# Conditioned transformer block with mLSTM attention, gated convolution and squared-ReLU MLP

A Trainium2 kernel in Tile, and a series of changes to it. Each change is traced through the code, then its result is given.

The kernel computes one block for 512 tokens with 256 context tokens: modulated normalisation, four mLSTM heads, a gated 31-tap convolution branch, and a squared-ReLU MLP with a final norm. Large matmuls split each fp32 operand into `hi` and `lo` F32R parts, and `mm3` issues three products into PSUM banks of tags "a" and "b", four slots each. Convolution tiles are produced by `glu_steps` within and between the heads; their statistics wait in `queue` as `lnstat` calls, which `pump` runs and which store each tile to `cdr` in DRAM. In the second half `cv`, `hmT` and `h2T` take turns in the one slot of tag "big", and `mod()` fills `modc` one column at a time for `row` to turn into broadcast rows. Tracked reads and writes of tiles, slot releases, and explicit `tc.issue_after` edges order the engines.

## The inputs

The reference program's inputs, by name, type and shape:

~~~text
x: float32 [1, 512, 1024]
c: float32 [1, 1024]
ctx: float32 [1, 256, 1024]
c_ctx: float32 [1024]
w_mod: float32 [1, 1024, 6144]
b_mod: float32 [1, 6144]
norm1_g: float32 [1, 1024]
w_in: float32 [1, 1024, 12304]
mlstm_gate_b: float32 [1, 16]
qk_conv_w: float32 [1, 5, 4096]
conv_dw_w: float32 [1, 31, 1024]
conv_ln_g: float32 [1, 1024]
conv_ln_b: float32 [1, 1024]
w_conv_out: float32 [1, 1024, 1024]
mlstm_norm_g: float32 [1, 2048]
w_mlstm_out: float32 [1, 2048, 1024]
w_out: float32 [1, 1024, 1024]
norm2_g: float32 [1, 1024]
w_ff1: float32 [1, 1024, 4096]
w_ff2: float32 [1, 4096, 1024]
final_g: float32 [1024]
~~~

## The kernel

This version passes the check below. Parts that the changes do not touch are left out, as marked.

~~~python
from collections import deque
from contextlib import ExitStack
import concourse.bass as bass
from concourse import mybir
from concourse._compat import with_exitstack
from concourse.masks import make_identity
F32 = mybir.dt.float32
F32R = mybir.dt.float32r
AF = mybir.ActivationFunctionType
ALU = mybir.AluOpType
P = 128
D = 1024
KT = D // P
T = 512
C = 256
TOK = C + T
NT = T // P
H = 4
HD = 512
FF = 4096
NFF = FF // P
NS = 6
NX = 5
NE = 2
NWM = 4
LOWP = 800
EPS = 1e-6
NEG = -1e30
KS = HD ** -0.5
O_BM = 0
O_G1 = O_BM + 48
O_G2 = O_G1 + KT
O_LG = O_G2 + KT
O_LB = O_LG + KT
O_MG = O_LB + KT
O_GB = O_MG + 16
O_QK = O_GB + 1
O_DW = O_QK + 32 * 5
NCOL = O_DW + KT * 31
@with_exitstack
def block(ctx, tc, a, out):
    nc = tc.nc
    mm = nc.tensor.matmul
    cst = ctx.enter_context(tc.tile_pool(name="cst", bufs=1))
    wp = ctx.enter_context(tc.tile_pool(name="wp", bufs=4))
    hp = ctx.enter_context(tc.tile_pool(name="hp", bufs=8))
    dr = ctx.enter_context(tc.tile_pool(name="dr", bufs=1, space=bass.MemoryType.DRAM))
    col = cst.tile([P, NCOL], F32, name="col")
    ident = cst.tile([P, P], F32, name="ident")
    make_identity(nc, ident)
    ones = cst.tile([P, P], F32, name="ones")
    nc.gpsimd.memset(ones, 1.0)
    nhalf = cst.tile([P, 8], F32, name="nhalf")
    nc.gpsimd.memset(nhalf, -0.5)
    epsc = cst.tile([P, 1], F32, name="epsc")
    nc.gpsimd.memset(epsc, EPS)
    modc = cst.tile([P, 6, KT], F32, name="modc")
    affc = cst.tile([P, KT], F32, name="affc")
    zm = cst.tile([P, 8, 64], F32, name="zm")
    lns = [cst.tile([P, T], F32, name=f"lns{i}") for i in range(2)]
    def ccol(o, n=1):
        return col[:, o:o + n]
    def rstd_(dst, ms, n):
        nc.gpsimd.tensor_scalar(out=dst, in0=ms, scalar1=1.0, scalar2=EPS, op0=ALU.mult, op1=ALU.add)
        nc.gpsimd.tensor_tensor(out=dst, in0=dst, in1=nhalf[:, :n], op=ALU.pow)
    def rstd2(sq):
        nc.gpsimd.tensor_scalar(out=sq[:, 2:3], in0=sq[:, 0:1], scalar1=sq[:, 1:2], scalar2=EPS, op0=ALU.add, op1=ALU.add)
        nc.gpsimd.tensor_tensor(out=sq[:, 3:4], in0=sq[:, 2:3], in1=nhalf[:, :1], op=ALU.pow)
    def wraw(nm="wraw"):
        return wp.tile([P, D], F32, tag="wraw", name=nm, bufs=3)
    wlast = [None]
    mlast = [None]
    def wpiece(src, shape, scale=None, pin=lambda e, f: f()):
        k, n = shape
        raw = wraw()
        hi = wp.tile([P, D], F32R, tag="whi", name="whi")
        lo = wp.tile([P, D], F32R, tag="wlo", name="wlo")
# ... lines 78 to 85 left out
    def mm3(dst, l, r, start, stop):
        mm(dst, lhsT=l[0], rhs=r[0], start=start, stop=False)
        mm(dst, lhsT=l[0], rhs=r[1], start=False, stop=False)
        mlast[0] = mm(dst, lhsT=l[1], rhs=r[0], start=False, stop=stop)
    def split(hi, lo, src):
        nc.scalar.copy(out=hi, in_=src)
        return nc.vector.tensor_tensor(out=lo, in0=src, in1=hi.bitcast(F32), op=ALU.subtract)
    hT = [hp.tile([P, 2, TOK], F32R, tag="h", name=f"hT{k}") for k in range(KT)]
    def hsl(k, lo_, n):
        return hT[k][:, 0, lo_:lo_ + n], hT[k][:, 1, lo_:lo_ + n]
    def projT(dst, w, base, width):
        o = 0
        while o < width:
            n = min(512, width - o)
            for k in range(KT):
                mm3(dst[:, o:o + n], (w[0][:, k, :], w[1][:, k, :]), hsl(k, base + o, n), k == 0, k == KT - 1)
            o += n
    def projN(dsts, w, kp, base):
        for t, dst in enumerate(dsts):
            for kk in range(2):
                k = 2 * kp + kk
                mm3(dst, hsl(k, base + t * P, P), (w[0][:, kk, :], w[1][:, kk, :]), k == 0, k == KT - 1)
    cdr = dr.tile([KT, P, T], F32, name="cdr")
    hd = dr.tile([16, P, T], F32, name="hd")
    Hd = dr.tile([64, TOK], F32, name="Hd")
    sd = dr.tile([NS + NX + NE, P, T], F32, name="sd")
    queue = deque()
    def pump(n):
        while n > 0 and queue:
            queue.popleft()()
            n -= 1
    with ExitStack() as hs:
        hq2 = hs.enter_context(tc.tile_pool(name="hq2", bufs=2))
        hqa = hs.enter_context(tc.tile_pool(name="hqa", bufs=1))
        hq = hs.enter_context(tc.tile_pool(name="hq", bufs=1))
        p0s = ExitStack()
        p0 = p0s.enter_context(tc.tile_pool(name="p0", bufs=1))
        p0b = p0s.enter_context(tc.tile_pool(name="p0b", bufs=2))
        ps = ctx.enter_context(tc.tile_pool(name="ps", bufs=4, space=bass.MemoryType.PSUM))
        def bank(nm):
            return ps.tile([P, 512], F32, tag="b", name=nm, bufs=4)
        def bank_a(nm):
            return ps.tile([P, 512], F32, tag="a", name=nm, bufs=4)
        def crow(src, nm):
            r_ = p0.tile([P, D], F32, name=nm)
            nc.sync.dma_start(out=r_[0:1, :], in_=src)
            for n in range(2):
                nn = slice(n * 512, (n + 1) * 512)
                pc = bank("pcr")
                mm(pc, lhsT=ones[0:1, :], rhs=r_[0:1, nn], start=True, stop=True)
                slu = nc.scalar.activation(out=r_[:, nn], in_=pc, func=AF.Silu)
            return r_, slu
        pins = {}
        def pin(e, f):
            if e in pins:
                with tc.issue_after(pins[e].ins):
                    pins[e] = f()
            else:
                pins[e] = f()
            return pins[e]
        cL, pins["act"] = crow(a["c"][0:1, :], "cL")
        ssq = p0.tile([P, 6], F32, name="ssq")
        rs = p0.tile([P, 6], F32, name="rs")
        def xload(t):
            xt = p0.tile([P, D], F32, name=f"xt{t}")
            src = a["ctx"][t * P:(t + 1) * P, :] if t < 2 else a["x"][(t - 2) * P:(t - 1) * P, :]
            nc.sync.dma_start(out=xt, in_=src)
            return xt
        def xstat(t, xt, dve=False):
            junk = p0.tile([P, D], F32, tag=f"jnk{int(dve)}", name="junk")
            acc = ssq[:, t:t + 1]
            if dve:
                pin("dve", lambda: nc.vector.scalar_tensor_tensor(out=junk, in0=xt, scalar=1.0 / D, in1=xt, op0=ALU.mult,
                                                                  op1=ALU.mult, accum_out=acc))
            else:
                pin("act", lambda: nc.scalar.activation(out=junk, in_=xt, func=AF.Square, scale=1.0 / 32.0, accum_out=acc))
            rstd_(rs[:, t:t + 1], ssq[:, t:t + 1], 1)
        def xscale(t, xt, n):
            return nc.vector.tensor_scalar(out=xt[:, :n], in0=xt[:, :n], scalar1=rs[:, t:t + 1], scalar2=None,
                                           op0=ALU.mult)
        m1 = p0.tile([P, 2, KT, 2], F32, name="m1")
        def modload(j, parts=(1, 0)):
            r = {}
            for s in parts:
                raw = p0.tile([P, D], F32, tag="wm", name="wm", bufs=NWM)
                nc.sync.dma_start(out=raw, in_=a["wmt"][s, j])
                r[s] = raw
            return r
        def moddot1(j, c, cv, raw, s):
            return nc.vector.scalar_tensor_tensor(out=raw, in0=raw, scalar=1.0, in1=cv, op0=ALU.mult, op1=ALU.mult,
                                                  accum_out=m1[:, c, j, s:s + 1])
        def moddot(j, c, cv, raws=None):
            raws = raws or modload(j)
            for s in (1, 0):
                moddot1(j, c, cv, raws[s], s)
            modaff(j, c)
        def modaff(j, c):
            for s in (1, 0):
                nc.vector.tensor_scalar(out=m1[:, c, j, s:s + 1], in0=m1[:, c, j, s:s + 1],
                                        scalar1=ccol(O_BM + s * KT + j), scalar2=None, op0=ALU.add)
            return nc.vector.tensor_scalar(out=m1[:, c, j, 1:2], in0=m1[:, c, j, 1:2], scalar1=1.0,
                                           scalar2=ccol(O_G1 + j), op0=ALU.add, op1=ALU.mult)
        def hmake(j, c, pt, tl, o, p=lambda e, f: f()):
            n = len(tl) * P
            for i, xt in enumerate(tl):
                p("pe", lambda: nc.tensor.transpose(pt[:, i * P:(i + 1) * P], xt[:, j * P:(j + 1) * P], ident))
            hf = p0b.tile([P, T], F32, tag="hf", name="hf")
            hi, lo = hT[j][:, 0, o:o + n], hT[j][:, 1, o:o + n]
            p("act", lambda: nc.scalar.activation(out=hf[:, :n], in_=pt[:, :n], func=AF.Identity,
                                                  scale=m1[:, c, j, 1:2], bias=m1[:, c, j, 0:1]))
            p("act", lambda: nc.scalar.copy(out=hi, in_=hf[:, :n]))
            p("dve", lambda: nc.vector.tensor_tensor(out=lo, in0=hf[:, :n], in1=hi.bitcast(F32), op=ALU.subtract))
# ... lines 198 to 207 left out
        pin("dve", lambda: modaff(0, 0))
        sacc = [(bank_a if i < 4 else bank)("sacc") for i in range(NS)]
        off = lambda e, f: f()
        def products(j, w, rng):
            for i in rng:
                mm3(sacc[i], (w[0][:, i, :], w[1][:, i, :]), hsl(j, C, T), j == 0, j == KT - 1)
            pins["pe"] = mlast[0]
        def xrest(t):
            x_ = xl[t][:, 3 * P:]
            pin("act", lambda: nc.scalar.activation(out=x_, in_=x_, func=AF.Copy, scale=rs[:, t + 2:t + 3]))
        wn = wpiece(a["was"][0], (NS, P), pin=pin)
        hmake(0, 0, bank("pt"), xl, C, pin)
        for j in range(KT):
            w = wn
            if j < KT - 1:
                wn = wpiece(a["was"][j + 1], (NS, P), pin=off if j else pin)
                moddot(j + 1, 0, cL)
            if j == 0:
# ... lines 226 to 228 left out
            if j < KT - 1:
                hmake(j + 1, 0, bank("pt"), xl, C, (lambda e, f: pin(e, f) if e == "pe" else f()) if j else pin)
            if j == 0:
                xrest(2)
                xrest(3)
            products(j, w, range(NS // 2, NS))
        xc = [xload(t) for t in range(2)]
        for t in range(2):
            junk = p0.tile([P, D], F32, tag="jnk0", name="junk")
            nc.scalar.activation(out=junk, in_=xc[t], func=AF.Square, scale=1.0 / 32.0, accum_out=ssq[:, t:t + 1])
            rstd_(rs[:, t:t + 1], ssq[:, t:t + 1], 1)
            xscale(t, xc[t], D)
        cC = p0.tile([P, D], F32, name="cC")
        nc.sync.dma_start(out=cC, in_=a["cc"][0:1, :].to_broadcast([P, D]))
        nc.scalar.activation(out=cC, in_=cC, func=AF.Silu)
        for i in range(NS):
            so = p0b.tile([P, T], F32, tag="hf", name="so")
            nc.scalar.activation(out=so, in_=sacc[i], func=AF.Sigmoid)
            nc.sync.dma_start(out=sd[i], in_=so)
        side = deque()
        def tick():
            if side:
                side.popleft()()
        def ctxpart(j):
            moddot(j, 1, cC)
            hmake(j, 1, bank("ptc"), xc, 0)
        for j in range(KT):
            side.append(lambda j=j: ctxpart(j))
        pools = {}
        def gates():
            with tc.tile_pool(name="p1", bufs=1) as p1:
# ... lines 260 to 263 left out
                msk = p1.tile([64, TOK], F32, name="msk")
                nc.sync.dma_start(out=msk, in_=a["msk"])
                one64 = p1.tile([64, TOK], F32, name="one64")
                nc.gpsimd.memset(one64, 1.0)
                Gs = p1.tile([P, TOK], F32, name="Gs")
                for r in range(4):
                    R = slice(32 * r, 32 * r + 32)
                    st = slice(None, None, -1) if r % 2 else slice(None)
                    gb = col[R, O_GB:O_GB + 1]
                    nc.scalar.activation(out=Gs[R, 0:C][:, st], in_=Gc[R, 0:C], func=AF.Identity, bias=gb)
                    nc.scalar.activation(out=Gs[R, C:TOK][:, st], in_=Gl[R, :], func=AF.Identity, bias=gb)
                zi = p1.tile([64, TOK], F32, name="zi")
                nc.scalar.copy(out=zi, in_=Gs[64:128, :])
                zf = Gs[0:64, :]
                L = p1.tile([64, TOK], F32, name="L")
# ... lines 279 to 282 left out
                LM = p1.tile([64, TOK], F32, name="LM")
                nc.vector.tensor_tensor(out=LM, in0=L, in1=msk, op=ALU.mult)
                Fr = p1.tile([64, TOK], F32, name="Fr")
                Qp = p1.tile([64, TOK + 2], F32, name="Qp")
                Mx = p1.tile([64, TOK], F32, name="Mx")
# ... lines 288 to 294 left out
                Hs = p1.tile([64, TOK], F32, name="Hs")
                Z = p1.tile([64, 2, T], F32, name="Z")
# ... lines 297 to 301 left out
                def finish():
                    pz = bank("pz")
                    for i in range(8):
                        nc.tensor.transpose(pz[:, i * 64:(i + 1) * 64], Z[:, i // 4, (i % 4) * P:(i % 4 + 1) * P],
                                            ident[0:64, 0:64])
                    nc.scalar.copy(out=zm.rearrange("p a b -> p (a b)"), in_=pz)
                return finish, p1
        def qk_tile(h, i, which, hi, lo):
            f = (16 if which == "k" else 0) + 4 * h + i
            w = wpiece(a["wqk"][f], (KT, P))
            raw = hq2.tile([P, 774], F32, tag="craw", name="craw")
            acc = hq2.tile([P, 770], F32, tag="cacc", name="cacc")
# ... lines 314 to 339 left out
        def glu_steps(j):
            up = hq2.tile([P, 8, 94], F32, tag="up", name="up")
            u = up[:, :, 15:79]
            def step(s):
# ... lines 344 to 347 left out
                if s:
                    nc.gpsimd.memset(up[:, :, 0:15], 0.0)
                    nc.gpsimd.memset(up[:, :, 79:94], 0.0)
                    nc.scalar.activation(out=u, in_=pv, func=AF.Sigmoid)
                else:
                    nc.vector.tensor_tensor(out=u, in0=pv, in1=u, op=ALU.mult)
                    conv31(j, up)
                tick()
            return [lambda: step(1), lambda: step(0)]
        def glu_tile(j):
            for st in glu_steps(j):
                st()
        def conv31(j, up):
            acc = hqa.tile([P, T], F32, tag="ca", name="ca", bufs=2)
            accv = acc.rearrange("p (r c) -> p r c", r=8)
            def tap(d):
                w_ = ccol(O_DW + 31 * j + d)
                if d == 0:
                    nc.scalar.activation(out=accv, in_=up[:, :, 0:64], func=AF.Copy, scale=w_)
                else:
                    nc.vector.scalar_tensor_tensor(out=accv, in0=up[:, :, d:d + 64], scalar=w_, in1=accv,
                                                   op0=ALU.mult, op1=ALU.add)
            with tc.high_priority(offset=-LOWP):
                for d in range(31):
                    tap(d)
            queue.append(lambda: lnstat(j, acc, up.rearrange("p r c -> p (r c)")[:, :T]))
        ln = {"m0": hqa.tile([P, T], F32, name="lnm0"), "s1": lns[0], "s2": lns[1]}
        def lnstat(j, acc, sq):
            if j == 0:
                pm0 = bank("pm0")
                mm(pm0, lhsT=ones, rhs=acc, start=True, stop=True)
                nc.scalar.activation(out=ln["m0"], in_=pm0, func=AF.Copy, scale=1.0 / P)
            nc.vector.tensor_tensor(out=acc, in0=acc, in1=ln["m0"], op=ALU.subtract)
            nc.sync.dma_start(out=cdr[j], in_=acc)
            if j == 0:
                nc.scalar.copy(out=ln["s1"], in_=acc)
                nc.scalar.activation(out=ln["s2"], in_=acc, func=AF.Square)
            else:
                nc.scalar.activation(out=sq, in_=acc, func=AF.Square)
                nc.vector.tensor_tensor(out=ln["s1"], in0=ln["s1"], in1=acc, op=ALU.add)
                nc.vector.tensor_tensor(out=ln["s2"], in0=ln["s2"], in1=sq, op=ALU.add)
        def lnfinish():
            mu, rv = ln["s1"], ln["s2"]
            p1_, p2_ = bank("ps1"), bank("ps2")
            mm(p1_, lhsT=ones, rhs=ln["s1"], start=True, stop=True)
            mm(p2_, lhsT=ones, rhs=ln["s2"], start=True, stop=True)
            nc.scalar.activation(out=mu, in_=p1_, func=AF.Copy, scale=1.0 / D)
            sq = hq2.tile([P, T], F32, tag="cacc", name="sq")
            nc.scalar.activation(out=sq, in_=mu, func=AF.Square)
            nc.vector.scalar_tensor_tensor(out=rv, in0=p2_, scalar=1.0 / D, in1=sq, op0=ALU.mult, op1=ALU.subtract)
            nc.vector.tensor_scalar(out=rv, in0=rv, scalar1=0.0, scalar2=None, op0=ALU.max)
            nc.scalar.activation(out=rv, in_=rv, func=AF.Sqrt, bias=epsc)
            nc.vector.reciprocal(out=rv, in_=rv)
        def ab_early(i):
            w = wpiece(a["wab"][i - NS], (KT, P))
            pg = bank("pab")
            projT(pg, w, C, T)
            so = hq2.tile([P, T], F32, tag="cacc", name="so")
            nc.scalar.activation(out=so, in_=pg, func=AF.Sigmoid)
            nc.sync.dma_start(out=sd[i], in_=so)
            tick()
        def k_proj(h):
            khi = pools["kv"].tile([P, 4, TOK], F32R, tag="kvh", name="khi")
            klo = pools["kv"].tile([P, 4, TOK], F32R, tag="kvl", name="klo")
            for i in range(4):
                qk_tile(h, i, "k", khi, klo)
            return khi, klo
        def q_proj(h):
            qhi = hq.tile([P, 4, T], F32R, tag="qh", name="qhi")
            qlo = hq.tile([P, 4, T], F32R, tag="ql", name="qlo")
            for i in range(4):
                qk_tile(h, i, "q", qhi, qlo)
            return qhi, qlo
        def p5_steps(h):
            sg = hq.tile([P, NT, HD], F32, tag="sg", name="sg")
            acc = []
            def step(kp):
                if kp == 0:
                    acc.extend(bank("p5") for _ in range(NT))
                projN(acc, wpiece(a["wp5"][h, kp], (2, HD)), kp, C)
                if kp == 3:
                    for t in range(NT):
                        nc.scalar.copy(out=sg[:, t, :], in_=acc[t])
            return sg, deque([lambda kp=kp: step(kp) for kp in range(4)])
        def attend(h, he, he2, khi, klo, qhi, qlo, more, mid):
            sg, p5 = p5_steps(h)
            def scores(t):
                sp = bank_a("spc"), bank_a("spl")
                tt = slice(t * P, (t + 1) * P)
                for x_, (o, n) in enumerate(((0, C), (C, T))):
                    for i in range(4):
                        mm3(sp[x_][:, :n], (qhi[:, i, tt], qlo[:, i, tt]),
                            (khi[:, i, o:o + n], klo[:, i, o:o + n]), i == 0, i == 3)
                return sp
# ... lines 442 to 445 left out
            for t in range(NT):
# ... lines 447 to 456 left out
                den = he2.tile([P, 4], F32, tag="den", name="den")
                E = []
                for d in range(2):
                    r = 32 * d + 4 * t + h
                    e = pools["E"].tile([P, TOK], F32, tag=f"E{d}", name=f"E{d}")
# ... lines 462 to 475 left out
                    E.append(e)
                nc.vector.tensor_tensor(out=den[:, 0:3:2], in0=den[:, 0:3:2], in1=den[:, 1:4:2], op=ALU.add)
                dn = he2.tile([P, 2], F32, tag="dn", name="dn")
                nc.vector.scalar_tensor_tensor(out=dn, in0=den[:, 0:3:2], scalar=-1.0, in1=den[:, 0:3:2],
                                               op0=ALU.mult, op1=ALU.max)
                r = 4 * t + h
                nc.vector.tensor_tensor(out=dn, in0=dn, in1=zm[:, 4 + t, r:r + 33:32], op=ALU.max)
                nc.vector.reciprocal(out=dn, in_=dn)
                pm_ = he.tile([P, TOK], F32, tag="pm_", name="pm_")
                nc.vector.tensor_scalar(out=pm_[:, :dg + P], in0=E[0][:, :dg + P], scalar1=dn[:, 0:1],
                                        scalar2=None, op0=ALU.mult)
                for o, n in ((0, C), (dg, P)):
                    nc.vector.scalar_tensor_tensor(out=pm_[:, o:o + n], in0=E[1][:, o:o + n], scalar=dn[:, 1:2],
                                                   in1=pm_[:, o:o + n], op0=ALU.mult, op1=ALU.add)
                if t < NT - 1:
                    nc.vector.tensor_scalar(out=pm_[:, dg + P:], in0=E[1][:, dg + P:], scalar1=dn[:, 1:2],
                                            scalar2=None, op0=ALU.mult)
                if t < 2:
                    pth = he.tile([P, 6, P], F32R, tag=f"pth{t}", name="pth")
                    ptl = he.tile([P, 6, P], F32R, tag=f"ptl{t}", name="ptl")
                else:
                    if t == 2:
                        pth2 = hq.tile([P, 2, 6, P], F32R, tag="qh", name="pth2")
                        ptl2 = hq.tile([P, 2, 6, P], F32R, tag="ql", name="ptl2")
                    pth, ptl = pth2[:, t - 2], ptl2[:, t - 2]
                for hf in range(2):
                    tp = bank("tp")
                    for j in range(3):
                        jj = 3 * hf + j
                        nc.tensor.transpose(tp[:, j * P:(j + 1) * P], pm_[:, jj * P:(jj + 1) * P], ident)
                    js = slice(3 * hf, 3 * hf + 3)
                    split(pth[:, js, :], ptl[:, js, :], tp[:, :384].rearrange("p (j t) -> p j t", j=3))
                Ps.append((pth, ptl))
            pump(9)
            nc.scalar.activation(out=sg, in_=sg, func=AF.Sigmoid)
            vhi = pools["kv"].tile([P, 6, HD], F32R, tag="kvh", name="vhi")
            vlo = pools["kv"].tile([P, 6, HD], F32R, tag="kvl", name="vlo")
            pv = [(bank_a if j < 2 else bank)("pv") for j in range(6)]
            for kp in range(4):
                projN(pv, wpiece(a["wv"][h, kp], (2, HD)), kp, 0)
            for j in range(6):
                split(vhi[:, j, :], vlo[:, j, :], pv[j])
            def store(t, hm):
                st = he2.tile([P, HD], F32, tag="st", name="st")
                if h == H - 1:
                    th = bank_a("th")
                    for i in range(4):
                        nc.tensor.transpose(th[:, i * P:(i + 1) * P], hm[:, i * P:(i + 1) * P], ident)
                    nc.scalar.copy(out=st, in_=th)
                    nc.sync.dma_start(out=hd[4 * h:4 * h + 4, :, t * P:(t + 1) * P].rearrange("i p t -> p i t"),
                                      in_=st.rearrange("p (i t) -> p i t", i=4))
                    return
                nc.vector.transpose(out=st, in_=hm)
                for i in range(4):
                    nc.sync.dma_start(
                        out=hd[4 * h:4 * h + 4, :, t * P + 32 * i:t * P + 32 * i + 32].rearrange(
                            "k (b r) c -> r (k b) c", r=32),
                        in_=st[32 * i:32 * i + 32, :].rearrange("r (b c) -> r b c", c=32))
            pend = None
            for t in range(NT):
                po = bank("po")
                for j in range(6):
                    mm3(po, (Ps[t][0][:, j, :], Ps[t][1][:, j, :]), (vhi[:, j, :], vlo[:, j, :]), j == 0, j == 5)
                hm = he2.tile([P, HD], F32, tag="hm", name="hm")
                sq = he2.tile([P, 2], F32, tag="sq", name="sq")
                nc.scalar.activation(out=hm, in_=po, func=AF.Square, scale=HD ** -0.5, accum_out=sq[:, 0:1])
                rstd_(sq[:, 1:2], sq[:, 0:1], 1)
                nc.vector.scalar_tensor_tensor(out=hm, in0=po, scalar=sq[:, 1:2], in1=sg[:, t, :],
                                               op0=ALU.mult, op1=ALU.mult)
                if h < H - 1:
                    store(t, hm)
                elif pend:
                    store(*pend)
                pend = (t, hm)
                if mid and t == 1:
                    mid()
            pump(9)
            if h == H - 1:
                store(*pend)
        for i in range(NS, NS + NX):
            ab_early(i)
        qh = q_proj(0)
        while side:
            tick()
        p0s.close()
        pools["kv"] = hs.enter_context(tc.tile_pool(name="kvp", bufs=1))
# ... lines 562 to 564 left out
        he = hs.enter_context(tc.tile_pool(name="he", bufs=1))
        he2 = hs.enter_context(tc.tile_pool(name="he2", bufs=2))
        pools["E"] = hs.enter_context(tc.tile_pool(name="heE", bufs=2))
        def lnend():
            pump(9)
            lnfinish()
        glus = iter(range(KT))
        for h in range(H):
            if h:
                kh = k_proj(h)
                if h == 1 or h == H - 1:
                    glu_tile(next(glus))
                qh = q_proj(h)
            if h < H - 1:
                attend(h, he, he2, *kh, *qh, lambda: glu_steps(next(glus)), None)
            else:
                attend(h, he, he2, *kh, *qh,
                              lambda: [lambda i=i: ab_early(i) for i in range(NS + NX, NS + NX + NE)], lnend)
            if h < H - 1:
                glu_tile(next(glus))
    with ExitStack() as fs:
        ma = fs.enter_context(tc.tile_pool(name="ma", bufs=1))
        mp = fs.enter_context(tc.tile_pool(name="mp", bufs=16))
        m1p = fs.enter_context(tc.tile_pool(name="m1p", bufs=1))
        m2p = fs.enter_context(tc.tile_pool(name="m2p", bufs=3))
        m3p = fs.enter_context(tc.tile_pool(name="m3p", bufs=1))
        def big(shape, dt, nm):
            return ma.tile(shape, dt, tag="big", name=nm)
        def m4(shape, dt, nm):
            return mp.tile(shape, dt, tag="m", name=nm, bufs=8)
        def s2(nm, dt=F32):
            return mp.tile([P, T], dt, tag="s", name=nm, bufs=16)
        def h6(shape, dt, nm):
            return hp.tile(shape, dt, tag="h", name=nm)
        def t2(nm, n=T):
            return m2p.tile([P, n], F32, tag="t2", name=nm)
        cvb = big([P, KT, T], F32, "cv")
        cv = [cvb[:, j, :] for j in range(KT)]
        for j in range(KT):
            nc.sync.dma_start(out=cv[j], in_=cdr[j])
        cB = m3p.tile([P, D], F32, tag="r1", name="cB")
        nc.sync.dma_start(out=cB, in_=a["c"][0:1, :].to_broadcast([P, D]))
        nc.scalar.activation(out=cB, in_=cB, func=AF.Silu)
        mods = deque((ch, j) for ch in (2, 3, 4, 5) for j in range(KT))
        mraw = deque()
        def modfetch():
            if mods:
                ch, j = mods.popleft()
                raw = wp.tile([P, D], F32, tag="wm", name="wmt", bufs=2)
                nc.gpsimd.dma_start(out=raw, in_=a["wmt"][ch, j])
                mraw.append((ch, j, raw))
        def mod(after=None):
            if not mraw:
                return
            ch, j, raw = mraw.popleft()
            with tc.issue_after((after or wlast[0]).ins):
                nc.vector.scalar_tensor_tensor(out=raw, in0=raw, scalar=1.0, in1=cB, op0=ALU.mult, op1=ALU.mult,
                                               accum_out=modc[:, ch, j:j + 1])
            if j == KT - 1:
                nc.vector.tensor_tensor(out=modc[:, ch, :], in0=modc[:, ch, :], in1=ccol(O_BM + ch * KT, KT),
                                        op=ALU.add)
            modfetch()
        modfetch()
        modfetch()
        for j in range(KT):
            nc.vector.tensor_tensor(out=cv[j], in0=cv[j], in1=lns[0], op=ALU.subtract)
            nc.vector.tensor_tensor(out=cv[j], in0=cv[j], in1=lns[1], op=ALU.mult)
            lsilu = nc.scalar.activation(out=cv[j], in_=cv[j], func=AF.Silu, scale=ccol(O_LG + j), bias=ccol(O_LB + j))
        sig = [s2(f"sig{i}") for i in range(16)]
        for i in range(NS + NX + NE):
            nc.sync.dma_start(out=sig[i], in_=sd[i])
        def ab_tile(i):
            w = wpiece(a["wab"][i - NS], (KT, P))
            pg = bank("pab")
            projT(pg, w, C, T)
            with tc.issue_after(lsilu.ins):
                nc.scalar.activation(out=sig[i], in_=pg, func=AF.Sigmoid)
        for i in range(NS + NX + NE, 16):
            ab_tile(i)
            mod()
        mod()
        act = []
        for j in range(KT):
            aj = m4([P, 2, T], F32R, "act")
            split(aj[:, 0, :], aj[:, 1, :], cv[j])
            act.append(aj)
        hm_ = []
        def hmload(k):
            if k == 0:
                hb = big([P, KT, 2, T], F32R, "hmT")
                hm_.extend(hb[:, i, :, :] for i in range(KT))
            if k >= KT:
                hm_.append(h6([P, 2, T], F32R, "hmT"))
            raw = t2("hraw")
            nc.sync.dma_start(out=raw, in_=hd[k])
            nc.scalar.activation(out=hm_[k][:, 0, :], in_=raw, func=AF.Copy, scale=ccol(O_MG + k))
            nc.vector.scalar_tensor_tensor(out=hm_[k][:, 1, :], in0=raw, scalar=ccol(O_MG + k),
                                           in1=hm_[k][:, 0, :].bitcast(F32), op0=ALU.mult, op1=ALU.subtract)
        for k in range(16):
            queue.append(lambda k=k: hmload(k))
        def row(src, r_, after=None):
            pr = bank("pr")
            with tc.issue_after((after or mlast[0]).ins):
                nc.tensor.transpose(pr[0:KT, 0:P], src, ident)
            t_ = t2("rowt", P)
            nc.scalar.copy(out=t_[0:KT, :], in_=pr[0:KT, 0:P])
            rd = dr.tile([KT, P], F32, name="rowd")
            nc.sync.dma_start(out=rd, in_=t_[0:KT, :])
            nc.sync.dma_start(out=r_, in_=rd.rearrange("j p -> (j p)")[None, :].to_broadcast([P, D]))
            return r_
        for j in range(KT):
# ... lines 676 to 679 left out
            nc.vector.tensor_tensor(out=sig[j], in0=pc, in1=sig[j], op=ALU.mult)
            pump(2)
            mod()
        ga1 = row(modc[:, 2, :], m1p.tile([P, D], F32, tag="r2", name="ga1"))
# ... lines 684 to 726 left out
        def w1first(i):
            raw = wraw()
            nc.sync.dma_start(out=raw, in_=a["w1"][i])
            hl = [[], []]
            for n in range(2):
                nn = slice(n * 512, (n + 1) * 512)
                hi, lo = s2("w1h", F32R), s2("w1l", F32R)
                split(hi, lo, raw[:, nn])
                for p_, x_ in ((0, hi), (1, lo)):
                    hl[p_] += [x_[:, k * P:(k + 1) * P] for k in range(4)]
            return hl
        w1 = [w1first(i) for i in range(4)]
        h2T = big([P, 2, KT, T], F32R, "h2T")
        sqs = [m2p.tile([P, 4], F32, name=f"ss{t}", bufs=1) for t in range(NT)]
        xhs = {}
        tlast = [None]
        def last_part(t, between=None):
            tt = slice(t * P, (t + 1) * P)
            for n in range(2):
# ... lines 746 to 757 left out
        def scaled(t, hf):
            hh = slice(hf * 512, (hf + 1) * 512)
            xh = xhs[t, hf] = t2("xh")
            nc.vector.scalar_tensor_tensor(out=xh, in0=x1[t][:, hh], scalar=sqs[t][:, 3:4], in1=aff2[:, hh],
                                           op0=ALU.mult, op1=ALU.mult)
            nc.vector.tensor_tensor(out=xh, in0=xh, in1=sh2[:, hh], op=ALU.add)
        def turned(t, after):
            tt = slice(t * P, (t + 1) * P)
            for hf in range(2):
                pt = bank_a("pt2")
                with tc.issue_after(after.ins):
                    for k in range(4):
                        nc.tensor.transpose(pt[:, k * P:(k + 1) * P], xhs[t, hf][:, k * P:(k + 1) * P], ident)
                ptv = pt.rearrange("p (k t) -> p k t", k=4)
                kk = slice(4 * hf, 4 * hf + 4)
                tlast[0] = split(h2T[:, 0, kk, tt], h2T[:, 1, kk, tt], ptv)
# ... lines 774 to 779 left out
        scaled(1, 1)
        last_part(3, lambda: turned(1, mlast[0]))
        scaled(2, 0)
        scaled(2, 1)
        def rest(i):
            if i == 1:
                scaled(3, 0)
                turned(2, mlast[0])
            elif i == 2:
                scaled(3, 1)
                turned(3, mlast[0])
        NG = 8
        fg = m3p.tile([P, D], F32, tag="r1", name="fg")
        nc.sync.dma_start(out=fg, in_=a["fg"][0:1, :].to_broadcast([P, D]))
        def w1load(g):
            r = []
            for i in range(4):
                w = wpiece(a["w1"][4 * g + i], (KT, P))
                r.append([[w[p_][:, k, :] for k in range(KT)] for p_ in range(2)])
                mod(tlast[0])
            return r
        def ff1(g, ws):
            r = []
            pfs = []
            if g == 0:
                pfs = [bank("pf") for _ in range(4)]
            for o, n in ((0, 256), (256, 256)) if g == 0 else ():
                for i in range(4):
                    for k in range(KT):
                        mm3(pfs[i][:, o:o + n], (ws[i][0][k], ws[i][1][k]),
                            (h2T[:, 0, k, o:o + n], h2T[:, 1, k, o:o + n]), k == 0, k == KT - 1)
                    if not o:
                        rest(i)
            for i in range(4):
                w = ws[i]
                if g == 0:
                    pf = pfs[i]
                else:
                    pf = bank("pf")
                    for k in range(KT):
                        mm3(pf, (w[0][k], w[1][k]), (h2T[:, 0, k, :], h2T[:, 1, k, :]), k == 0, k == KT - 1)
                rl = t2("rl")
                nc.scalar.activation(out=rl, in_=pf, func=AF.Relu)
                nc.scalar.activation(out=rl, in_=rl, func=AF.Square)
                ft = h6([P, 2, T], F32R, "fT") if g % 2 == 0 else m4([P, 2, T], F32R, "fT")
                split(ft[:, 0, :], ft[:, 1, :], rl)
                r.append(ft)
            return r
        def w2load(g):
            r = []
            for i in range(4):
                raw = wraw("w2raw")
                nc.sync.dma_start(out=raw, in_=a["w2"][4 * g + i])
                nc.vector.tensor_tensor(out=raw, in0=raw, in1=ga2, op=ALU.mult)
                hi = m4([P, D], F32R, "w2h")
                nc.scalar.copy(out=hi, in_=raw)
                lo = []
                for n in range(2):
                    nn = slice(n * 512, (n + 1) * 512)
                    l_ = s2("w2l", F32R)
                    nc.vector.tensor_tensor(out=l_, in0=raw[:, nn], in1=hi[:, nn].bitcast(F32), op=ALU.subtract)
                    lo.append(l_)
                r.append((hi, lo))
            return r
        def ff2(g, ft, w2):
            for t in range(NT):
                tt = slice(t * P, (t + 1) * P)
                if g == NG - 1:
                    sq = m2p.tile([P, 4], F32, tag="ss", name="ss")
                for n in range(2):
                    nn = slice(n * 512, (n + 1) * 512)
                    pf = bank("pf2")
                    for i in range(4):
                        mm3(pf, (ft[i][:, 0, tt], ft[i][:, 1, tt]), (w2[i][0][:, nn], w2[i][1][n]), i == 0, i == 3)
                    nc.vector.tensor_tensor(out=x1[t][:, nn], in0=pf, in1=x1[t][:, nn], op=ALU.add)
                    if g == NG - 1:
                        if n == 0:
                            xo = h6([P, D], F32, "xo")
                        nc.vector.tensor_tensor(out=xo[:, nn], in0=x1[t][:, nn], in1=fg[:, nn], op=ALU.mult)
                        nc.scalar.activation(out=pf, in_=x1[t][:, nn], func=AF.Square, scale=1.0 / 32.0,
                                             accum_out=sq[:, n:n + 1])
                        if n == 0:
                            nc.vector.tensor_scalar(out=sq[:, 2:3], in0=sq[:, 0:1], scalar1=EPS, scalar2=None,
                                                    op0=ALU.add)
                if g == NG - 1:
                    nc.scalar.activation(out=sq[:, 3:4], in_=sq[:, 1:2], func=AF.Sqrt, bias=sq[:, 2:3])
                    nc.vector.reciprocal(out=sq[:, 3:4], in_=sq[:, 3:4])
                    for n in range(2):
                        nn = slice(n * 512, (n + 1) * 512)
                        if n:
                            nc.scalar.activation(out=xo[:, nn], in_=xo[:, nn], func=AF.Copy, scale=sq[:, 3:4])
                        else:
                            nc.vector.tensor_scalar(out=xo[:, nn], in0=xo[:, nn], scalar1=sq[:, 3:4],
                                                    scalar2=None, op0=ALU.mult)
                        (nc.scalar if n else nc.sync).dma_start(out=out[t * P:(t + 1) * P, nn], in_=xo[:, nn])
        prev = None
        for g in range(NG):
            ft = ff1(g, w1)
            m_ = mlast[0]
            if g + 1 < NG:
                w1 = w1load(g + 1)
            if g == 0:
                ga2 = row(modc[:, 5, :], m1p.tile([P, D], F32, tag="r2", name="ga2"), m_)
            if prev is not None:
                ff2(*prev)
            w2 = w2load(g)
            prev = (g, ft, w2)
        ff2(*prev)
def _layout(np, i):
    x = np.ascontiguousarray
    f = {k: np.asarray(v) for k, v in i.items()}
    w_in = f["w_in"][0]
    d = {"x": x(f["x"][0]), "ctx": x(f["ctx"][0]), "c": x(f["c"]), "fg": x(f["final_g"][None, :])}
    def cols(v, n=P):
        return v.reshape(-1, n).T
    def tiles(w, n):
        k, m = w.shape
        return x(w.reshape(k // P, P, m // n, n).transpose(2, 1, 0, 3))
    gcol = np.zeros(P, np.int64)
    for r in range(P):
        kind = 1 if r < 64 else 0
        dirn = (r // 32) % 2
        gcol[r] = dirn * 8 + kind * 4 + r % 4
# ... lines 903 to 905 left out
    d["col"] = x(np.concatenate([
        cols(f["b_mod"][0]), cols(f["norm1_g"][0]), cols(f["norm2_g"][0]), cols(f["conv_ln_g"][0]),
        cols(f["conv_ln_b"][0]), cols(f["mlstm_norm_g"][0]), gb[gcol][:, None], qw, dw], axis=1))
    wm = f["w_mod"][0]
    d["wmt"] = x(wm.T.reshape(6, KT, P, D))
# ... lines 911 to 914 left out
    def nat(w):
        return x(w.reshape(4, 2, P, H, HD).transpose(3, 0, 2, 1, 4).reshape(H, 4, P, -1))
# ... lines 917 to 936 left out
def build(shapes):
    import concourse.bacc as bacc
    import concourse.tile as tile
    nc = bacc.Bacc("TRN2", target_bir_lowering=False, num_devices=1, dynamic_dma_scratch_size=4096)
    aps = {k: nc.dram_tensor(f"in_{k}", s, F32, kind="ExternalInput").ap() for k, s in shapes.items()}
    out = nc.dram_tensor("out_0_dram", (T, D), F32, kind="ExternalOutput").ap()
    with tile.TileContext(nc) as tc:
        block(tc, aps, out)
    return nc
def kernel(**inputs):
    import numpy as np
    from concourse.bass_utils import run_bass_kernel_spmd
    d = _layout(np, inputs)
    nc = build({k: v.shape for k, v in d.items()})
    r = run_bass_kernel_spmd(nc, [{f"in_{k}": v for k, v in d.items()}], core_ids=[0])
    return np.asarray(r.results[0]["out_0_dram"]).reshape(1, T, D)
~~~

## The check

Each version is built for the chip and then run in the instruction-level simulator with its race detector on. The run must end, and the outputs must be finite and agree with the reference within bounds. A version can fail by a data race (a PSUM bank conflict among them), a semaphore race, a deadlock, NaN or inf, wrong values, a read of memory that it has not written, or a refusal by the build. The simulator fills memory that was never written with NaN and refuses most reads of bytes that still belong to an earlier tile. Tile gives a tile its slot at its first write; tiles of one tag take their slots in the order in which the code first writes them, while other ready work may be reordered; a deadlock over slots is found when the kernel is built.

## Change 1, to the kernel above

~~~diff
--- before.py
+++ after.py
@@ -581,7 +581,7 @@
                 attend(h, he, he2, *kh, *qh,
                               lambda: [lambda i=i: ab_early(i) for i in range(NS + NX, NS + NX + NE)], lnend)
             if h < H - 1:
-                glu_tile(next(glus))
+                glu_tile(2 * h + 2)
     with ExitStack() as fs:
         ma = fs.enter_context(tc.tile_pool(name="ma", bufs=1))
         mp = fs.enter_context(tc.tile_pool(name="mp", bufs=16))
@@ -642,7 +642,6 @@
         for i in range(NS + NX + NE, 16):
             ab_tile(i)
             mod()
-        mod()
         act = []
         for j in range(KT):
             aj = m4([P, 2, T], F32R, "act")
~~~

The change passes 2 * h + 2 to the glu_tile call that follows attend, in place of next(glus), and removes the mod() call after the ab_tile loop. Two things are to be checked: whether the last column of modc[:, 5, :] is written before row reads it for ga2, and whether the explicit indices and those drawn from glus together cover each j below KT exactly once.

`mods` holds 32 entries, chunks 2 to 5 by eight columns, and each `mod()` works off the next one through `mraw`, so column 7 of `modc[:, 5, :]` is the 32nd. Without the removed call every later column comes one call later. Its reader, the transpose in `row` for `ga2`, is issued after the last matmul of `ff1(0, w1)`, which reads `h2T`. `cv`, `hmT` and `h2T` share the one slot of tag "big" in that order, so the loads of `cv` from `cdr` come before this reader.

`glus` yields 0 to 7. The kernel draws from it in five `glu_tile` calls, so the lambdas passed as `more` draw three at most; a ninth draw would exhaust it. Now `glu_tile(2 * h + 2)` uses 2, 4 and 6 and draws nothing. The five remaining draws yield 0 to 4.

Indices 2 and 4 occur twice, 5 and 7 never. `cdr[j]` is stored by `lnstat(j, ...)`, which `conv31(j, up)` queues. At j = 5, `nc.sync.dma_start(out=cv[j], in_=cdr[j])` reads a block of DRAM that nothing wrote.

Verdict: it produces NaN or inf.

Result: the version produced NaN or inf.

~~~text
NonfiniteError: cdr_91 has 65536 nan elements, 100%
~~~

## Change 2, to the kernel above

~~~diff
--- before.py
+++ after.py
@@ -853,25 +853,20 @@
                         mm3(pf, (ft[i][:, 0, tt], ft[i][:, 1, tt]), (w2[i][0][:, nn], w2[i][1][n]), i == 0, i == 3)
                     nc.vector.tensor_tensor(out=x1[t][:, nn], in0=pf, in1=x1[t][:, nn], op=ALU.add)
                     if g == NG - 1:
-                        if n == 0:
-                            xo = h6([P, D], F32, "xo")
-                        nc.vector.tensor_tensor(out=xo[:, nn], in0=x1[t][:, nn], in1=fg[:, nn], op=ALU.mult)
-                        nc.scalar.activation(out=pf, in_=x1[t][:, nn], func=AF.Square, scale=1.0 / 32.0,
+                        xh = t2("xh")
+                        nc.scalar.activation(out=xh, in_=x1[t][:, nn], func=AF.Square, scale=1.0 / 32.0,
                                              accum_out=sq[:, n:n + 1])
-                        if n == 0:
-                            nc.vector.tensor_scalar(out=sq[:, 2:3], in0=sq[:, 0:1], scalar1=EPS, scalar2=None,
-                                                    op0=ALU.add)
+                        nc.vector.tensor_tensor(out=x1[t][:, nn], in0=x1[t][:, nn], in1=fg[:, nn], op=ALU.mult)
                 if g == NG - 1:
-                    nc.scalar.activation(out=sq[:, 3:4], in_=sq[:, 1:2], func=AF.Sqrt, bias=sq[:, 2:3])
-                    nc.vector.reciprocal(out=sq[:, 3:4], in_=sq[:, 3:4])
+                    rstd2(sq)
                     for n in range(2):
                         nn = slice(n * 512, (n + 1) * 512)
                         if n:
-                            nc.scalar.activation(out=xo[:, nn], in_=xo[:, nn], func=AF.Copy, scale=sq[:, 3:4])
+                            nc.vector.tensor_scalar(out=x1[t][:, nn], in0=x1[t][:, nn], scalar1=sq[:, 3:4],
+                                                    scalar2=None, op0=ALU.mult)
                         else:
-                            nc.vector.tensor_scalar(out=xo[:, nn], in0=xo[:, nn], scalar1=sq[:, 3:4],
-                                                    scalar2=None, op0=ALU.mult)
-                        (nc.scalar if n else nc.sync).dma_start(out=out[t * P:(t + 1) * P, nn], in_=xo[:, nn])
+                            nc.scalar.activation(out=x1[t][:, nn], in_=x1[t][:, nn], func=AF.Copy, scale=sq[:, 3:4])
+                        nc.sync.dma_start(out=out[t * P:(t + 1) * P, nn], in_=x1[t][:, nn])
         prev = None
         for g in range(NG):
             ft = ff1(g, w1)
~~~

The change reworks the last group's normalisation in ff2: squares go to an xh tile, x1 is multiplied by fg, scaled and stored in place, and rstd2 replaces the Sqrt and reciprocal. Two things are to be checked: whether each Square reads x1[t][:, nn] before the fg product overwrites it, and whether rstd2 leaves in sq[:, 3:4] the inverse root of both halves' sum plus EPS.

For each half the vector add writes `x1[t][:, nn]`, the scalar engine's Square reads it into `xh`, and only then does the code issue the product with `fg` into the same columns. The product's write is tracked against the Square's read, so it waits for it. `xh` takes one of three "t2" slots, is read by nobody and is released after the Square, so the eight `xh` tiles pass through without a circle.

Square with scale 1/32 accumulates the sum of x²/1024, and D is 1024, so `sq[:, 0:1]` and `sq[:, 1:2]` are the two halves' shares of the mean. `rstd2` adds both and EPS into `sq[:, 2:3]`, then raises that to `nhalf`, which a memset set to -0.5, in `sq[:, 3:4]`. Its operands come from `m2p` and `cst`, both SBUF pools; the Trainium skill's "PSUM — Partial Sum Buffer" bars GpSimd from PSUM, which holds neither.

Each half is then scaled in place after its `fg` product and stored after the scaling. Four `t` by two `n` give eight stores, covering all 512 rows and 1024 columns of `out`.

Verdict: it passes the check.

Result: the version passed the check.

## Change 3, on top of change 2

~~~diff
--- before.py
+++ after.py
@@ -375,7 +375,8 @@
         def lnstat(j, acc, sq):
             if j == 0:
                 pm0 = bank("pm0")
-                mm(pm0, lhsT=ones, rhs=acc, start=True, stop=True)
+                with tc.issue_after(mlast[0].ins):
+                    mm(pm0, lhsT=ones, rhs=acc, start=True, stop=True)
                 nc.scalar.activation(out=ln["m0"], in_=pm0, func=AF.Copy, scale=1.0 / P)
             nc.vector.tensor_tensor(out=acc, in0=acc, in1=ln["m0"], op=ALU.subtract)
             nc.sync.dma_start(out=cdr[j], in_=acc)
@@ -506,7 +507,7 @@
                     js = slice(3 * hf, 3 * hf + 3)
                     split(pth[:, js, :], ptl[:, js, :], tp[:, :384].rearrange("p (j t) -> p j t", j=3))
                 Ps.append((pth, ptl))
-            pump(9)
+            pump(9 if h else 0)
             nc.scalar.activation(out=sg, in_=sg, func=AF.Sigmoid)
             vhi = pools["kv"].tile([P, 6, HD], F32R, tag="kvh", name="vhi")
             vlo = pools["kv"].tile([P, 6, HD], F32R, tag="kvl", name="vlo")
@@ -549,7 +550,7 @@
                 pend = (t, hm)
                 if mid and t == 1:
                     mid()
-            pump(9)
+            pump(9 if h else 0)
             if h == H - 1:
                 store(*pend)
         for i in range(NS, NS + NX):
@@ -572,6 +573,7 @@
         for h in range(H):
             if h:
                 kh = k_proj(h)
+                pump(9)
                 if h == 1 or h == H - 1:
                     glu_tile(next(glus))
                 qh = q_proj(h)
@@ -808,8 +810,6 @@
                     for k in range(KT):
                         mm3(pfs[i][:, o:o + n], (ws[i][0][k], ws[i][1][k]),
                             (h2T[:, 0, k, o:o + n], h2T[:, 1, k, o:o + n]), k == 0, k == KT - 1)
-                    if not o:
-                        rest(i)
             for i in range(4):
                 w = ws[i]
                 if g == 0:
~~~

The change orders the pm0 matmul after mlast[0], moves the first head's pumping to after the next k_proj, and drops the rest(i) call from ff1. Two things are to be checked: whether the queued lnstat calls free the "ca" and "up" tiles before a third of either tag is written, and whether all columns of h2T are written before ff1 reads them.

Tags "ca" and "up" have two slots each. Head 0 uses j = 0 through `more` and j = 1 in the `glu_tile` after `attend`, leaving at most two `lnstat` calls queued. At h = 1, `pump(9)` stands after `k_proj(h)` and before the `glu_tile` of j = 2, so whichever of them still wait are issued before a third tile of either tag. The edge on the `pm0` matmul points back to a matmul already issued. This place holds.

`h2T` is [P, 2, KT, T], and `turned(t, ...)` writes its 128 columns `tt`. `turned(2, mlast[0])` and `turned(3, mlast[0])` stand, in the printed lines, only inside `rest`, and the deleted line was its one caller. An earlier `turned(2, ...)` would lack `xhs[2, hf]`, which `scaled(2, 0)` and `scaled(2, 1)` set just before `rest` is defined; `scaled(3, ...)` is itself seen only in `rest`.

So columns 256 to 511 are never written. `ff1` at g = 0 takes `(256, 256)` as its second pass and reads exactly those. `hmT` and `h2T` each fill 32 KiB per partition in the single "big" slot, so these bytes still belong to `hmT`; a chip would multiply its stale values.

Verdict: it reads memory that it has not written, or goes out of bounds.

Result: the version read memory that it had not written, or went out of bounds.

~~~text
RuntimeError: Attempt to read data for sbuf tensor h2T_7999 (id: 887) accessed memory that's potentially conflicting with
  - hmT_6865 (line 594, id: 707)
~~~
